# A change to a kernel

A Trainium2 kernel in raw Bass. Each change is traced through the code before it is run; then its result is given, and at the end why.

## The inputs

From the reference program:

~~~python
D_MODEL = 1024
BATCH = 1
SEQ = 256
DEPTH = 2
HEAD_DIM = 64
N_HEADS = D_MODEL // HEAD_DIM
MIX_WIDTH = N_HEADS * HEAD_DIM
N_MIXERS = 3
Q_BLOCK = 128
ROPE_THETA = 10000.0
EPS = 1e-6
NEG_INF = -1e30
BIG = 1e30
SCALE = HEAD_DIM ** -0.5
NSA_KV_HEADS = 4
NSA_CMP_LEN = 32
NSA_CMP_STRIDE = 16
NSA_SLC_LEN = 64
NSA_TOPK = 16
NSA_WINDOW = 512
NSA_Q_BLOCK = 64
A_IN = MIX_WIDTH + 6 * NSA_KV_HEADS * HEAD_DIM + 3 * N_HEADS + MIX_WIDTH
SWA_KV_HEADS = 2
SWA_WINDOW = 128
B_IN = MIX_WIDTH + 2 * SWA_KV_HEADS * HEAD_DIM + MIX_WIDTH
C_IN = 3 * MIX_WIDTH + N_HEADS + MIX_WIDTH
DEPTH_2 = 1
CHUNK = 64
N_META = 16
QBLK = 128
SB_HEADS = 8
SB_HEAD_DIM = D_MODEL // SB_HEADS
DF_HEADS = 8
DF_HEAD_DIM = D_MODEL // (2 * DF_HEADS)
SB_W = SB_HEADS * SB_HEAD_DIM
DF_QK_W = DF_HEADS * 2 * DF_HEAD_DIM
DF_V_W = DF_HEADS * 2 * DF_HEAD_DIM
IN_W = 3 * SB_W + 2 * DF_QK_W + DF_V_W
D_FF = -(-(8 * D_MODEL) // (3 * 256)) * 256
_drawn_inputs = setup_inputs
def setup_inputs(seed=0):
    out = dict(first_inputs(seed))
    for name, value in second_inputs(seed + 1).items():
        if name != "x":
            out[name + "_2"] = value
    return out
def setup_inputs(seed=0):
    import zlib
    import numpy as np
    out = dict(_drawn_inputs(seed))
    spreads = {}
    factors = {'norm_gains': 6.056,
     'a_q_gain': 8.0,
     'a_k_gain': 8.0,
     'a_cmp_pos': 3.177,
     'b_q_gain': 8.0,
     'b_k_gain': 8.0,
     'b_sinks': 64.0,
     'b_gate_2': 22.488,
     'lam_q1_2': 24.248,
     'subln_g_2': 71.064,
     'meta_2': 8.0,
     'norm_mix_g_2': 8.0,
     'w_gate_2': 4.451,
     'lam_k1_2': 7.657,
     'lam_q2_2': 8.0,
     'lam_k2_2': 8.0,
     'w_br_sb_2': 5.866,
     'norm_ffn_g_2': 8.0,
     'w_ffn_gate_2': 3.647,
     'w_ffn_up_2': 3.422,
     'w_ffn_down_2': 3.42}
    for name, (base, spread) in spreads.items():
        noise = np.random.default_rng([zlib.crc32(name.encode()), seed]).standard_normal(out[name].shape)
        drawn = base * np.exp(spread * noise) if base else spread * noise
        out[name] = jnp.asarray(drawn.astype(out[name].dtype))
    for name, factor in factors.items():
        out[name] = (out[name] * factor).astype(out[name].dtype)
    return out
~~~

## The kernel

This version passes the check below. Parts that the changes do not touch are left out, as marked.

~~~python
from contextlib import ExitStack
import numpy as np
import concourse.bass as bass
from concourse import mybir
F = mybir.dt.float32
R = mybir.dt.float32r
B16 = mybir.dt.bfloat16
I32 = mybir.dt.int32
ACT = mybir.ActivationFunctionType
ALU = mybir.AluOpType
X = mybir.AxisListType.X
P = 128
D = 1024
T = 256
KT = D // P
HD = 64
NH = 16
EPS = 1e-6
NEG = -1e30
META = 16
MP = 32
D_FF = 2816
FFP = D_FF // 256
CMP = 15
RAW = 3
RING = 4
SLOT = 1024
COL = (0, P + MP)
W_H = 2 * P + MP + P
KEYS = 2 * P + MP
# ... lines 31 to 37 left out
    for tt in range(2):
# ... lines 39 to 56 left out
def weight_plan(w):
    chunks = []
    first = {}
# ... lines 60 to 67 left out
        for half in range(2):
            add(name, v[:, 4 * half:4 * half + 4, c0:c0 + width], 4, width, 2, "rows")
    def out_panels(name, m, first=(0, 512)):
        v = m.rearrange("(a p) n -> p a n", p=P)
        for half in range(2):
# ... lines 73 to 110 left out
    tm("ffn", w["w_ffn_gate"], 0)
    tm("ffn", w["w_ffn_up"], 0)
    for p in range(2, FFP):
        fm("ffn", w["w_ffn_gate"], 256 * p)
        fm("ffn", w["w_ffn_up"], 256 * p)
        for q in range(0 if p == 2 else p - 1, p):
            add("ffn", down[:, 2 * q:2 * q + 2, :], 2, D, 2, "rows")
    add("ffn", down[:, 2 * FFP - 2:2 * FFP, :], 2, D, 2, "rows")
    return chunks, first, count[0]
def program(nc, io, out):
    chunks, first, NSUB = weight_plan(io)
    sub_of = []
# ... lines 123 to 128 stand in the diff
        raw = sb("raw", [P, RAW, 2 * SLOT])
        w_hi = sb("w_hi", [P, RING, SLOT], R)
        w_lo = sb("w_lo", [P, RING, SLOT], R)
        h = sb("h", [P, 2, KT, W_H], R)
        h_hi, h_lo = h[:, 0], h[:, 1]
        o1_hi = sb("o1_hi", [P, KT, T], R)
        o1_lo = sb("o1_lo", [P, KT, T], R)
        o2 = sb("o2", [P, 2, KT, T], R)
        o2_hi, o2_lo = o2[:, 0], o2[:, 1]
        ar = sb("ar", [P, 14848])
        xres = sb("xres", [P, 2, D])
        xn = sb("xn", [P, 2 * D])
# ... lines 141 to 150 left out
        ps = [pairs[i // 2][:, i % 2, :] for i in range(8)]
        S = {}
# ... lines 153 to 181 left out
        kT_pos = ar[:, 8192:10752].rearrange("p (k n) -> p k n", k=2)[:, :, 1024:1280]
# ... lines 183 to 197 left out
        sv = ar[:, 4352:7424].rearrange("p (t n) -> p t n", t=3)
# ... lines 199 to 205 left out
        fin_g = ar[:, 11776:12800]
        fin_y = ar[:, 0:2048].rearrange("p (t n) -> p t n", t=2)
        sm = small
        st_ss = sm[:, 744:760].rearrange("p (n t h) -> p n t h", n=4, t=2)
        st_var, st_rs = sm[:, 8:16], sm[:, 16:24]
# ... lines 211 to 229 left out
        osd = sm[:, 672:720]
# ... lines 231 to 241 left out
        gain_row = tmp[:, 0:D]
        def q8(tt, p):
            return qr[:, tt, 512 * p:512 * p + 512].rearrange("p (h d) -> p h d", d=HD)
        def rawsub(s):
            n, j = sub_of[s]
            view, a, b, subs, how, s0 = chunks[n]
            t = raw[:, n % RAW, 0:a * b].rearrange("p (a b) -> p a b", a=a)
            if how == "rows":
                return t[:, j * a // subs:(j + 1) * a // subs, :], a // subs, b
            return t[:, :, j * b // subs:(j + 1) * b // subs], a, b // subs
        def split(ring, s):
# ... lines 253 to 260 stand in the diff
        SKB = (0, 1, 2, 0, 1, 2, 0, 2)
        def tok(part, kt):
            return (h_hi, h_lo)[part][:, kt, 0:2 * COL[1]].rearrange("p (a b) -> p a b", b=COL[1])[:, :, 0:P]
        def both_parts(kt):
            return h[:, :, kt, 0:2 * COL[1]].rearrange("p i (a b) -> p i a b", b=COL[1])[:, :, :, 0:P]
# ... lines 266 to 291 left out
        def pt_wide(j, u):
            return NJ - NJ // 3 + 2 * j + u + 1
        def tbank(phase, e):
# ... lines 295 to 300 stand in the diff
            sp.dma_start(xres[:, 0, :], xd[:, 0, :]).then_inc(S["ld_x0"], 16)
            def rows(dst, src):
                sp.dma_start(dst, src).then_inc(S["ld_rows"], 16)
            def weights(n):
                view, a, b, subs, how, s0 = chunks[n]
# ... lines 306 to 309 left out
            sp.dma_start(xres[:, 1, :], xd[:, 1, :]).then_inc(S["ld_x1"], 16)
            rows(rows_in[0:8], io["norm_mix_g"].rearrange("l (a p) -> (l a) p", p=P))
            rows(rows_in[8:24], io["b_gate"].rearrange("l (a p) -> (l a) p", p=P))
            rows(rows_in[24:56], io["a_cmp_pos"].rearrange("o k (a b) d -> (o k a) (b d)", b=2))
# ... lines 314 to 332 left out
            for n in range(5, len(chunks)):
                if n == 23:
                    sp.wait_ge(S["ot_lo"], 4)
                    sp.dma_start(meta_in, io["meta"]).then_inc(S["ld_meta"], 16)
# ... lines 337 to 339 left out
                if n == len(chunks) - 20:
                    sp.wait_ge(S["d_pv"], 8)
                    sp.dma_start(fin_g, io["norm_final_g"].partition_broadcast(P)).then_inc(S["ld_fin"], 16)
            outd = out.rearrange("b (t p) d -> p (b t) d", p=P)
            for tt in range(2):
                sp.wait_ge(S["fin"], tt + 1)
                sp.dma_start(outd[:, tt, 512:D], fin_y[:, tt, 512:D]).then_inc(S["stored"], 16)
            sp.wait_ge(S["stored"], 64)
        @block.tensor
        def _(pe):
# ... lines 350 to 353 left out
            def three(o, lh, ll, rh, rl, start, stop):
                mm(o, lh, rh, start=start, stop=False)
                mm(o, lh, rl, start=False, stop=False)
                return mm(o, ll, rh, start=False, stop=stop)
            def meta_rows(o, both, rh, rl, start, stop):
                mm(o, both, rh, start=start, stop=False)
                return mm(o, both, rl, start=False, stop=stop)
            def tm_half(s, j, kt, xh_, xl_, banks, width=512, k_first=0, k_last=KT - 1, free=None):
                wh, wl = split(w_hi, s), split(w_lo, s)
# ... lines 363 to 371 left out
            def tm_panel(name_s, xh_, xl_, banks, width=512, rows=2, first_q=0, last_q=None):
                for q in range(first_q, KT // rows if last_q is None else last_q):
# ... lines 374 to 377 left out
                    last.then_inc(S["sub_used"], 1)
            def fm_tile(s, rhs_h, rhs_l, o):
                weights_ready(s)
                wh, wl = split(w_hi, s), split(w_lo, s)
                for kt in range(KT):
                    last = three(o, wh[:, kt, :], wl[:, kt, :], rhs_h(kt), rhs_l(kt), kt == 0, kt == KT - 1)
                last.then_inc(S["sub_used"], 1)
            def wide_tile(s, both, rhs_h, o):
                weights_ready(s)
                wh, wl = split(w_hi, s), split(w_lo, s)
                for kt in range(KT):
# ... lines 389 to 391 left out
                    if kt == KT - 2:
                        mm(o[:, 0:T], wl[:, kt + 1, :], rhs_h(kt + 1), start=False, stop=False, skip_group_check=True)
                last.then_inc(S["sub_used"], 1)
            hx = lambda t: lambda kt: [t[:, kt, COL[i]:COL[i] + P] for i in range(2)]
            hxm = lambda t: lambda kt: [t[:, kt, COL[0]:COL[0] + P], t[:, kt, COL[1]:COL[1] + P], h_hi[:, kt, KEYS:KEYS + P]]
            ox = lambda t: lambda kt: [t[:, kt, P * i:P * i + P] for i in range(2)]
            hq = lambda part: lambda kt: tok(part, kt)
            hk = lambda t: lambda kt: t[:, kt, 0:KEYS]
            om = lambda t: lambda kt: t[:, kt, :]
            def norm_transposes(n, tt):
                for half in range(2):
                    pe.wait_ge(S["n_xn"], 4 * n + 2 * tt + half + 1)
                    for j in range(4):
                        a = D * tt + P * (4 * half + j)
# ... lines 406 to 437 stand in the diff
                    if e >= (4 if phase else 8):
                        pe.wait_ge(S["tq_dve"], 12 if phase else e - 7)
                    for j, t in enumerate(src):
# ... lines 441 to 453 left out
            def attention(z0):
                def scores(j):
# ... lines 456 to 464 left out
                    rows = b[:, :].rearrange("p (r n) -> p r n", n=w)
# ... lines 466 to 492 left out
                def pv(j):
# ... lines 494 to 501 left out
                    for br in brs:
                        for kt in range(qt + 1):
                            for i, h in enumerate(heads):
                                lo, c = 64 * (h % 2), T * (h // 2 % 2) + P * qt
# ... lines 506 to 525 left out
            def wide_attention(z0, s_out):
                n = len(WIDE)
                def scores(j):
# ... lines 529 to 538 left out
                    for u in range(2):
                        rows = b[:, u, :].rearrange("p (r n) -> p r n", n=w)
# ... lines 541 to 566 left out
                def pv(j):
# ... lines 568 to 574 left out
                    for i in range(len(heads) // 2):
                        for kt in range(qt + 1):
                            for u in range(2):
                                h = heads[2 * i + u]
                                lo, c = 64 * u, T * (h // 2 % 2) + P * qt
# ... lines 580 to 604 left out
            def out_first(s0, q):
# ... lines 606 to 610 left out
                last.then_inc(S["sub_used"], 1)
            def out_projection(n, ready, base, step, s0, x, hi_lo):
                th, tl = hi_lo
                for q in range(4):
# ... lines 615 to 625 left out
                    last.then_inc(S["sub_used"], 1)
                def rows(q, tt):
                    s = s0 + 4 + q
                    wh, wl = split(w_hi, s), split(w_lo, s)
                    for j in range(2):
                        kt = 4 + 2 * (q % 2) + j
                        last = three(ps[2 * (q // 2) + tt][:, :], x(th)(kt)[tt], x(tl)(kt)[tt], wh[:, j, :], wl[:, j, :], False, kt == KT - 1)
                    return last
                for q in range(4):
                    if q < 2:
                        pe.wait_ge(S[ready], base + step * (q + 3))
                    weights_ready(s0 + 4 + q)
                    last = rows(q, 0)
                    if q % 2:
                        last.then_inc(S["o_ps"], 1)
                for q in range(4):
# ... lines 642 to 647 stand in the diff
            pe.wait_ge(S["ld_rows"], 48)
            nc.tensor.transpose(ps[7][:, 0:56], rows_in, ident[0:56, 0:56]).then_inc(S["gcol_ps"], 1)
            tm_panel(first["a_q"] + 4, hx(h_hi), hx(h_lo), (2, 3))
            tm_panel(first["a_c"], hx(h_hi), hx(h_lo), (4, 5))
            pe.wait_ge(S["gcol_sb"], 1)
            tm_panel(first["a_s"], hx(h_hi), hx(h_lo), (6, 7))
            pe.wait_ge(S["rp_free"], 6)
            pe.wait_ge(S["rp_act"], 6)
            pe.wait_ge(S["rp_c"], 2)
            head_transposes(0, 0, k_tiles(0, 4) + k_tiles(1, 4))
            tm_panel(first["a_w"], hx(h_hi), hx(h_lo), (4, 5))
# ... lines 659 to 665 stand in the diff
                    mm(ps[2][0:48, 0:T], both[:, kt, 0:48], tok(1, kt), start=False, stop=False, skip_group_check=True)
                o = mm(ps[2][0:96, 0:T], both[:, kt, :], tok(0, kt), start=kt == 0, stop=last)
                if not last:
                    mm(ps[2][0:48, 0:T], both[:, kt, 0:48], tok(1, kt), start=False, stop=False, skip_group_check=True)
            o.then_inc(S["sub_used"], 1)
# ... lines 671 to 714 left out
            wh, wl = split(w_hi, za + 5), split(w_lo, za + 5)
# ... lines 716 to 718 left out
            last.then_inc(S["sub_used"], 1)
# ... lines 720 to 740 left out
            pe.wait_ge(S["n_lo"], 12)
# ... lines 742 to 747 left out
            def z_scores(quad, hh):
# ... lines 749 to 754 left out
                rows = b[:, :].rearrange("p (a n) -> p a n", n=T)
# ... lines 756 to 876 left out
            def d_scores(h):
# ... lines 878 to 883 left out
                for a, w, q in ((0, 160, 0), (160, 288, P)):
                    for c in range(2):
                        lo = 64 * c
# ... lines 887 to 955 left out
                fm_tile(first["br_df"] + f, om(o2_hi), om(o2_lo), ps[f % 4][:, 0:T])
# ... lines 957 to 962 left out
            a_hi = o2_hi[:, :, :].rearrange("p a n -> p (a n)").rearrange("p (i f n) -> p i f n", i=4, f=2)
            a_lo = o2_lo[:, :, :].rearrange("p a n -> p (a n)").rearrange("p (i f n) -> p i f n", i=4, f=2)
# ... lines 965 to 972 left out
            def down(p, s):
                pe.wait_ge(S["f_lo"], max(p + 1, 2))
                for f in range(2):
                    weights_ready(s + f)
                    wh, wl = split(w_hi, s + f), split(w_lo, s + f)
                    for tt in range(2):
                        for half in range(2):
                            lh, ll = (t[:, p % 2, f, P * tt:P * tt + P] for t in (a_hi, a_lo))
                            last = three(ps[4 + 2 * tt + half][:, :], lh, ll, wh[:, 0, 512 * half:512 * half + 512],
                                         wl[:, 0, 512 * half:512 * half + 512], p == 0 and f == 0, False)
                    last.then_inc(S["sub_used"], 1)
# ... lines 984 to 994 left out
                for q in range(0 if p == 2 else p - 1, p):
                    down(q, s)
                    s += 2
# ... lines 998 to 1011 stand in the diff
            A = nc.scalar.activation
            def split_hi_to(n):
                while nxt[0] < min(n, NSUB):
# ... lines 1015 to 1022 stand in the diff
                if n:
                    act.wait_ge(S["x_new"], 4 * n - 4 + 2 * tt + half + 1)
                elif half == 0:
                    act.wait_ge(S[f"ld_x{tt}"], 16)
                A(ps[2 * half + tt][:, :], xres[:, tt, 512 * half:512 * half + 512], ACT.Square, scale=float(D) ** -0.5, accum_out=st_ss[:, n, tt, half:half + 1])\
                    .then_inc(S["n_sq"], 1)
            def norm_hi(n, tt):
                for half in range(2):
                    act.wait_ge(S["n_tr"], 4 * n + 2 * tt + half + 1)
# ... lines 1032 to 1047 stand in the diff
                if v_dst is not None:
                    i = nc.scalar.copy(v_dst, v_src)
                    if nq == 0:
                        i.then_inc(S["rp_act"], 1)
# ... lines 1052 to 1055 left out
                A(tmp[:, 1024:1024 + nq], ps[bank][:, 0:nq], ACT.Square).then_inc(S["rp_act"], 1)
# ... lines 1057 to 1064 left out
            def q_hi(e, tt, half):
                act.wait_ge(S["tq_ps"], e + 1)
                b = tbank(0, e)[:, :].rearrange("p (a n) -> p a n", a=4)
                for u, (lo, inc) in enumerate(((0, "act"), (64, "tq_hi"))):
                    nc.scalar.copy(q_st[lo:lo + 64, 4 * half:4 * half + 4, u, P * tt:P * tt + P], b[lo:lo + 64]).then_inc(S[inc], 1)
# ... lines 1070 to 1077 left out
            def z_tanh(phase, z0, f):
                act.wait_ge(S["sub_used"], z0 + f + 1)
                A(zs[:, f, :], z_bank(phase, f)[:, 0:T], ACT.Tanh, scale=0.5).then_inc(S["z_t"], 1)
# ... lines 1081 to 1085 left out
            def attention(z0):
                for j in range(NJ + LAG + 2):
# ... lines 1088 to 1090 left out
                    if 0 <= v < NJ and v % 3 != 2:
# ... lines 1092 to 1095 left out
                        nc.scalar.copy(xn[:, 512 * k:512 * k + 512], ps[4 + k][:, :]).then_inc(S["pt_sb"], 1)
# ... lines 1097 to 1107 left out
                    if j == 1:
                        act.wait_ge(S["cm_sub"], 1)
                        A(pc, pc, ACT.Exp).then_inc(S["cm_exp"], 1)
# ... lines 1111 to 1114 left out
            def wide_attention(z0):
                n = len(WIDE)
                for j in range(n + LAGW + 3):
# ... lines 1118 to 1120 left out
                    if 0 <= v < n:
                        for u in range(2):
# ... lines 1123 to 1125 left out
                            nc.scalar.copy(xn[:, 1024 * (v % 2) + 512 * u:1024 * (v % 2) + 512 * u + 512], ps[4 + u]).then_inc(S["pt_sb"], 1)
                    if j < n:
# ... lines 1128 to 1136 left out
                        for u in range(2):
                            for i in range(nb):
                                r = c + nb * u + i
                                A(t[:, 512 * u + w * i:512 * u + w * i + w], b[:, u, w * i:w * i + w], ACT.Exp, bias=nmax[:, r:r + 1],
                                  accum_out=sums[:, r:r + 1]).then_inc(S["p_exp" if i == nb - 1 else "act"], 1)
# ... lines 1142 to 1165 left out
            s0 = first["a_q"]
# ... lines 1167 to 1326 left out
            A(lam[:, 2:4], lam[:, 0:2], ACT.Exp).then_inc(S["lam"], 1)
            def df_squares(h):
                act.wait_ge(S["d_o"], h + 1)
                for tt in range(2):
# ... lines 1331 to 1333 left out
                    A(xn[:, 1280:1280 + P], odf[:, tt, P * h:P * h + P], ACT.Square, accum_out=osd[:, n:n + 1]).then_inc(S["odn_sq"], 1)
            for u in range(16):
# ... lines 1336 to 1341 left out
                A(t[:, 0:160], b[:, 0:160], ACT.Exp, bias=nmax[:, 2 * u:2 * u + 1], accum_out=sums[:, 2 * u:2 * u + 1]).then_inc(S["act"], 1)
                A(t[:, 160:448], b[:, 160:448], ACT.Exp, bias=nmax[:, 2 * u + 1:2 * u + 2], accum_out=sums[:, 2 * u + 1:2 * u + 2]).then_inc(S["d_p"], 1)
                split_hi_to(first["gate"] + u + RING)
                act.wait_ge(S["sub_used"], first["gate"] + u + 1)
                if u == 0:
                    act.wait_ge(S["pool"], 1)
                A(gth[:, u, :], ps[u % 2][:, 0:T], ACT.Tanh, scale=0.5, bias=hbias[:, u:u + 1]).then_inc(S["gt_t"], 1)
# ... lines 1349 to 1364 left out
            a_hi = o2_hi[:, :, :].rearrange("p a n -> p (a n)")
            split_hi_to(s + 7)
            act.wait_ge(S["sub_used"], s + 4)
            for tt in range(2):
                A(ffa[:, tt, :], ps[tt][:, :], ACT.Tanh, scale=0.5).then_inc(S["f_t"], 1)
                split_hi_to(s + 8 + tt)
            s += 8
            for p in range(2, FFP):
                split_hi_to(s + 1 + RING)
                act.wait_ge(S["sub_used"], s + 2)
# ... lines 1375 to 1378 left out
                A(ffa[:, p % 2, :], tmp[:, 0:512], ACT.Tanh, scale=0.5).then_inc(S["f_t"], 1)
                if p == 2:
                    for half in range(2):
                        act.wait_ge(S["f_tr"], half + 1)
                        nc.scalar.copy(a_hi[:, 512 * half:512 * half + 512], ps[4 + half][:, :]).then_inc(S["f_hi"], 1)
                split_hi_to(s + 3 + RING)
                act.wait_ge(S["sub_used"], s + 4)
                nc.scalar.copy(tmp[:, 512:1024].rearrange("p (f n) -> p f n", f=2), pairs[1][:, :, T:2 * T]).then_inc(S["f_c"], 1)
                act.wait_ge(S["f_a"], 2 * p + 2)
                act.wait_ge(S["sub_used"], s + 6 if p == 2 else s)
                nc.scalar.copy(a_hi[:, 512 * (p % 2):512 * (p % 2) + 512], ffa[:, 2 + p % 2, :]).then_inc(S["f_hi"], 1)
# ... lines 1390 to 1400 stand in the diff
                A(fin_y[:, tt, 0:512], fin_y[:, tt, 0:512], ACT.Copy, scale=osd[:, 34 + tt:35 + tt]).then_inc(S["fin_a"], 1)
                act.wait_ge(S["fin_a"], tt + 1)
                act.dma_start(outd[:, tt, 0:512], fin_y[:, tt, 0:512]).then_inc(S["stored"], 16)
        @block.vector
        def _(dve):
# ... lines 1406 to 1408 left out
            def link(ins):
                chain[0] += 1
                ins.then_inc(S["dve"], 1)
                dve.wait_ge(S["dve"], chain[0])
            def split_lo_to(n):
# ... lines 1414 to 1421 stand in the diff
                for half in range(2):
                    dve.wait_ge(S["n_hi"], 4 * n + 2 * tt + half + 1)
# ... lines 1424 to 1434 stand in the diff
                    a = 512 * half
                    V.scalar_tensor_tensor(out=xn[:, D * tt + a:D * tt + a + 512], in0=xres[:, tt, a:a + 512], scalar=st_rs[:, c:c + 1],
                                           in1=gain_row[:, a:a + 512], op0=ALU.mult, op1=ALU.mult).then_inc(S["n_xn"], 1)
            def rope_item(i, done_act, bank, heads, tab, tt, out, norm_i):
                w = heads * HD
                dve.wait_ge(S["rp_act"], done_act)
                if norm_i is not None:
# ... lines 1442 to 1444 left out
                    V.tensor_scalar(rp_va[:, 0:heads], rp_ss[:, 0:heads], 1.0 / HD, EPS, ALU.mult, ALU.add).then_inc(S["rp_sum"], 1)
# ... lines 1446 to 1456 left out
                done = "rp_c" if norm_i is None else "rp_raw"
                V.tensor_tensor(out, a, b, ALU.add).then_inc(S[done], 1)
                dve.wait_ge(S[done], tt + 1 if norm_i is None else norm_i + 1)
            def q_lo(e, tt, half):
                dve.wait_ge(S["tq_hi"], e - 3)
                b = tbank(0, e)[:, :].rearrange("p (a n) -> p a n", a=4)
                for u, (lo, to) in enumerate(((0, 64), (64, 0))):
                    dst = q_st[to:to + 64, 4 * half:4 * half + 4, u, P * tt:P * tt + P]
                    hi_ = q_st[lo:lo + 64, 4 * half:4 * half + 4, u, P * tt:P * tt + P]
                    V.tensor_tensor(dst, b[lo:lo + 64], hi_.bitcast(F), ALU.subtract).then_inc(S["tq_dve" if u else "dve"], 1)
# ... lines 1467 to 1476 left out
            def meta_tokens():
                dve.wait_ge(S["m_ps"], 1)
                V.tensor_tensor(mt, ps[5][:, 0:P].rearrange("p (a n) -> p a n", a=KT), bc(gcol[:, 0:8], [P, KT, META], 2), ALU.mult).then_inc(S["m_mt"], 1)
            def meta_halves():
                dve.wait_ge(S["m_mt"], 1)
                keys = [t[:, :, P:P + MP].rearrange("p a (r n) -> p a r n", n=META) for t in (h_hi, h_lo)]
                rows = h_hi[:, :, KEYS:KEYS + P].rearrange("p a (r i n) -> p a r i n", i=2, n=META)
                link(V.tensor_copy(keys[0], bc(mt, [P, KT, 2, META], 2)))
                V.tensor_tensor(keys[1], bc(mt, [P, KT, 2, META], 2), keys[0].bitcast(F), ALU.subtract).then_inc(S["m_h"], 1)
                V.tensor_copy(rows[:, :, :, 0], bc(mt, [P, KT, 4, META], 2)).then_inc(S["m_h"], 1)
# ... lines 1487 to 1502 left out
            def attention(z0):
# ... lines 1504 to 1539 left out
                for j in range(NJ + LAG + 3):
# ... lines 1541 to 1544 left out
                    if 1 <= j <= 2:
                        z_gate(0, 5 + j)
                    if j == 16:
# ... lines 1548 to 1554 stand in the diff
                    if 0 <= v < NJ and v % 3 == 2:
                        dve.wait_ge(S["pt_ps"], v + 1)
                        dve.wait_ge(S["pv"], v - 1)
                        V.tensor_copy(xn[:, 512 * (v % 2):512 * (v % 2) + 512], ps[4 + v % 2][:, :]).then_inc(S["pt_dve"], 1)
                    q = quad_at(j)
                    if q is not None:
# ... lines 1561 to 1565 left out
                    if q is not None:
# ... lines 1567 to 1617 left out
            def residual(n, s0, tt, half):
                if tt == 0:
                    dve.wait_ge(S["o_ps"], 2 * n - 2 + half + 1)
                else:
                    dve.wait_ge(S["sub_used"], s0 + 6 + 2 * half)
                xx = xres[:, tt, 512 * half:512 * half + 512]
# ... lines 1624 to 1647 stand in the diff
            dve.wait_ge(S["ld_pos"], 16)
            dve.wait_ge(S["ld_cst"], 16)
            link(V.tensor_copy(posf, pos_i[:, :]))
# ... lines 1651 to 1656 left out
            c2 = float(np.array([int(np.float32(two_pi - c1).view(np.uint32)) & 0xFFFFF000], np.uint32).view(np.float32)[0])
            c3 = float(two_pi - c1 - c2)
            dve.wait_ge(S["n_lo"], 4)
# ... lines 1660 to 1674 left out
            V.memset(st_var[:, 0:1], 0.0).then_inc(S["staged"], 1)
# ... lines 1676 to 1687 left out
            dve.wait_ge(S["cm_pos"], 1)
            V.tensor_copy(kT_pos[:, :, 0:32:2], gcol[:, 24:56].rearrange("p (k l) -> p k l", k=2)).then_inc(S["cm_posw"], 1)
# ... lines 1690 to 1933 left out
            for h in range(10):
# ... lines 1935 to 1955 left out
                if 1 <= h <= 8:
# ... lines 1957 to 1960 left out
                    V.tensor_copy(xn[:, 640 * (v % 2):640 * (v % 2) + 384], ps[4][:, 0:384]).then_inc(S["d_wt"], 1)
                    V.tensor_copy(xn[0:MP, 640 * (v % 2) + 384:640 * (v % 2) + 640], ps[5][0:MP, 0:T]).then_inc(S["d_wt"], 1)
# ... lines 1963 to 1970 left out
            def br_sb_gated(f):
                dve.wait_ge(S["sub_used"], first["br_sb"] + f + 1)
# ... lines 1973 to 1988 left out
            for f in range(10):
                if f < 8:
                    split_lo_to(first["br_df"] + f + RING)
                    dve.wait_ge(S["sub_used"], first["br_df"] + f + 1)
# ... lines 1993 to 2000 left out
            a_hi = o2_hi[:, :, :].rearrange("p a n -> p (a n)")
            a_lo = o2_lo[:, :, :].rearrange("p a n -> p (a n)")
# ... lines 2003 to 2008 left out
            dve.wait_ge(S["sub_used"], s + 8)
# ... lines 2010 to 2017 left out
            for p in range(2, FFP):
# ... lines 2019 to 2024 left out
                if p == 2:
                    for half in range(2):
                        dve.wait_ge(S["f_hi"], half + 1)
                        V.tensor_tensor(a_lo[:, 512 * half:512 * half + 512], ps[4 + half][:, :], a_hi[:, 512 * half:512 * half + 512].bitcast(F),
# ... lines 2029 to 2035 left out
                dve.wait_ge(S["f_hi"], p + 1)
                V.tensor_tensor(a_lo[:, 512 * (p % 2):512 * (p % 2) + 512], ffa[:, 2 + p % 2, :], a_hi[:, 512 * (p % 2):512 * (p % 2) + 512].bitcast(F),
                                ALU.subtract).then_inc(S["f_lo"], 1)
# ... lines 2039 to 2055 stand in the diff
                V.tensor_scalar(fin_y[:, tt, 512:D], fin_y[:, tt, 512:D], osd[:, 34 + tt:35 + tt], None, ALU.mult).then_inc(S["fin"], 1)
        @block.gpsimd
        def _(pool):
            G = nc.gpsimd
            def rstd(dst, var, wait, count, done):
                pool.wait_ge(S[wait], count)
                n = var.shape[-1]
# ... lines 2063 to 2071 stand in the diff
                if i:
                    pool.wait_ge(S["rp_out"], i)
                rstd(rp_rs[:, 0:heads], rp_va[:, 0:heads], "rp_sum", i + 1, "rp_rstd")
                pool.wait_ge(S["rp_rstd"], i + 1)
# ... lines 2076 to 2078 left out
                G.tensor_tensor(out, out, r, ALU.mult).then_inc(S["rp_out"], 1)
            def weigh():
                for j, (qt, heads, brs) in enumerate(JOBS):
# ... lines 2082 to 2084 left out
                    G.tensor_tensor(t, t, bc(facs[:, c:c + nb], [P, nb, P * (qt + 1)], 2), ALU.mult).then_inc(S["p_ready"], 1)
            def weigh_wide():
                for j, (qt, heads) in enumerate(WIDE):
                    nb, c = 4 // (qt + 1), 8 * (j % 4)
                    pool.wait_ge(S["p_fac"], NJ + j + 1)
                    for u in range(2):
                        t = p_buf[j % 3][:, 512 * u:512 * u + 512].rearrange("p (r n) -> p r n", r=nb)
                        G.tensor_tensor(t, t, bc(facs[:, c + nb * u:c + nb * u + nb], [P, nb, P * (qt + 1)], 2), ALU.mult).then_inc(S["p_ready"], 1)
            def load_gain(n, row, wait, count):
                pool.wait_ge(S[wait], count)
                G.dma_start(gain_row, row.partition_broadcast(P)[:, 0]).then_inc(S[f"ld_gain{n}"], 16)
            G.memset(kT_pos, 0.0).then_inc(S["cm_pos"], 1)
# ... lines 2097 to 2101 left out
            G.tensor_copy(msk[:, :], ar[:, 0:2 * P]).then_inc(S["conv"], 1)
            G.tensor_copy(crr[:, :], ar[:, G_TRI:G_END]).then_inc(S["conv"], 1)
# ... lines 2104 to 2118 left out
            G.tensor_scalar(hbias, gcol[:, 8:24], 0.5, None, ALU.mult).then_inc(S["half_bias"], 1)
            pool.wait_ge(S["ld_misc"], 96)
            pool.wait_ge(S["half_bias"], 1)
            G.tensor_scalar(sub_g[:, :], sub_g[:, :], 0.8, None, ALU.mult).then_inc(S["pool"], 1)
            for h in range(13):
                if h < 8:
                    if h >= 2:
                        pool.wait_ge(S["d_ps"], 2 * (h - 1))
                    G.tensor_scalar(id_slope[:, h % 2, :], ident, -(2.0 ** -(h + 1)), None, ALU.mult).then_inc(S["idsl"], 1)
# ... lines 2128 to 2145 left out
def kernel(**inputs):
# ... lines 2147 to 2152 left out
    for name, source in _INS.items():
# ... lines 2154 to 2157 left out
        io[name] = nc.dram_tensor(f"in_{name}", a.shape, _mybir.dt.from_np(a.dtype), kind="ExternalInput").ap()
    for name, a in zip(("c_keep", "c_stage"), shape_constants()):
        arrays[f"in_{name}"] = a
        io[name] = nc.dram_tensor(f"in_{name}", a.shape, _mybir.dt.from_np(a.dtype), kind="ExternalInput").ap()
# ... lines 2162 to 2165 left out
~~~

## The check

Each version is built for the chip and then run in the instruction-level simulator with its race detector on. The run must end, and the outputs must be finite and agree with the reference within bounds. A version can fail by a data race, a semaphore race, a deadlock, NaN or inf, wrong values, a read of memory that it has not written, or a refusal by the build. The simulator fills memory that was never written with NaN and refuses most reads of bytes that still belong to an earlier tile. The race detector takes semaphore waits and drains, with what follows from them, as order. Queue order serves between TensorE's matmuls and transposes, except in the row-tile case below; on another engine it does not order a compute instruction's write after an earlier compute instruction's read, whatever the distance. It also counts as data races, when nothing orders them, two engines on one PSUM bank and 32-partition quadrant, reads included; two matmuls from different row tiles of one tiling mode into one bank and quadrant; and two Pool instructions in which different Q7 cores both read or both write the same 16 partitions, the cores being counted from each operand's start partition. A wait on an engine's compute instruction covers its earlier compute instructions. Most reads of SBUF or PSUM bytes last written under another tensor's name are refused, padding included.

## Change 1, to the kernel above

~~~diff
--- before.py
+++ after.py
@@ -123,6 +123,11 @@
     for n, (view, a, b, subs, how, s0) in enumerate(chunks):
         for j in range(subs):
             sub_of.append((n, j))
+    guest = {first[n] + i: i for n in ("b_q", "sv", "ffn") for i in range(2)}
+    order = [s for s in range(NSUB) if s not in guest]
+    slot = {s: k % RING for k, s in enumerate(order)}
+    before = {s: order[k - RING] for k, s in enumerate(order) if k >= RING}
+    before[first["ffn"]] = first["br_df"] + 7
     with ExitStack() as ctx:
         def sb(name, shape, dt=F):
             return ctx.enter_context(nc.sbuf_tensor(name, shape, dt))
@@ -253,8 +258,10 @@
             _, a, b = rawsub(s)
             if s == first["a_gl"]:
                 lo = 0 if ring is w_hi else 48
-                return w_hi[:, s % RING, 0:2 * a * b].rearrange("p (a b) -> p a b", a=a)[:, :, lo:lo + b]
-            return ring[:, s % RING, 0:a * b].rearrange("p (a b) -> p a b", a=a)
+                return w_hi[:, slot[s], 0:2 * a * b].rearrange("p (a b) -> p a b", a=a)[:, :, lo:lo + b]
+            if s in guest:
+                return o2[:, 0 if ring is w_hi else 1].rearrange("p a n -> p (a n)")[:, SLOT * guest[s]:SLOT * guest[s] + a * b].rearrange("p (a b) -> p a b", a=a)
+            return ring[:, slot[s], 0:a * b].rearrange("p (a b) -> p a b", a=a)
         def zb_log(hh):
             return tmp[:, 384 * hh:384 * hh + (384 if hh < 4 else T)]
         ZB = (3, 4, 6, 7, 5)
@@ -295,6 +302,7 @@
             return ps[(6, 7, 4, 5, 4, 5)[e] if phase else (0, 1, 2, 3, 6, 7, 4, 5, 6, 7, 4, 5)[e]]
         def z_bank(phase, f):
             return ps[6 + f % 2 if phase and f >= 3 else f % 2]
+        LAST = ((0, 0, 512), (0, 512, 512), (1, 0, 512), (1, 512, 256), (1, 768, 256))
         @block.sync
         def _(sp):
             xd = io["x"].rearrange("b (t p) d -> p (b t) d", p=P)
@@ -406,32 +414,35 @@
                         last = nc.tensor.transpose(ps[4 + 2 * tt + half][:, P * j:P * j + P], xn[:, a:a + P], ident)
                     last.then_inc(S["n_tr"], 1)
             def first_panel(n, name_s, banks, meta=None):
-                x_ = [hx(h_hi), hx(h_lo)] if meta is None else [hxm(h_hi), hxm(h_lo)]
                 def rows(q, i):
-                    s = name_s + q
-                    wh, wl = split(w_hi, s), split(w_lo, s)
+                    wh, wl = split(w_hi, name_s + q), split(w_lo, name_s + q)
+                    o = ps[banks[i]][:, :]
+                    c = COL[i]
+                    if q % 2 == 0:
+                        pe.wait_ge(S["n_hi"], 4 * n + 2 * i + q // 2 + 1)
+                    for j in range(2):
+                        for k, w in enumerate((wh, wl)):
+                            mm(o, h_hi[:, 2 * q + j, c:c + P], w[:, j, :], start=q + j + k == 0, stop=False)
+                    if q % 2 == 0:
+                        pe.wait_ge(S["n_lo"], 4 * n + 2 * i + q // 2 + 1)
+                    for j in range(2):
+                        last = mm(o, h_lo[:, 2 * q + j, c:c + P], wh[:, j, :], start=False, stop=q == 3 and j == 1)
+                    return last
+                def meta_part(q):
+                    wh, wl = split(w_hi, name_s + q), split(w_lo, name_s + q)
                     for j in range(2):
                         kt = 2 * q + j
-                        o = ps[banks[i]][:, :]
-                        if i < 2:
-                            last = three(o, x_[0](kt)[i], x_[1](kt)[i], wh[:, j, :], wl[:, j, :], kt == 0, kt == KT - 1)
-                        else:
-                            last = meta_rows(o, x_[0](kt)[i], wh[:, j, :], wl[:, j, :], kt == 0, kt == KT - 1)
-                    return last
+                        meta_rows(ps[banks[2]][:, :], h_hi[:, kt, KEYS:KEYS + P], wh[:, j, :], wl[:, j, :], kt == 0, kt == KT - 1)
                 for q in range(4):
                     weights_ready(name_s + q)
-                    if q % 2 == 0:
-                        pe.wait_ge(S["n_lo"], 4 * n + q // 2 + 1)
                     rows(q, 0)
                     if meta is not None:
                         if q == 0:
                             pe.wait_ge(S[meta], 3)
-                        rows(q, 2)
+                        meta_part(q)
                     if q == (2 if n else 1):
                         norm_transposes(n, 1)
                 for q in range(4):
-                    if q % 2 == 0:
-                        pe.wait_ge(S["n_lo"], 4 * n + 2 + q // 2 + 1)
                     rows(q, 1).then_inc(S["sub_used"], 1)
             def head_transposes(e0, phase, srcs):
                 for e, src in enumerate(srcs, e0):
@@ -642,6 +653,9 @@
                     rows(q, 1).then_inc(S["sub_used"], 1)
                     if q == 2:
                         norm_transposes(n, 0)
+            pe.wait_ge(S["cm_pos"], 1)
+            for i in range(9):
+                mm(ps[7][:, 0:T], kT_pos[:, 0, 0:P], kT_pos[:, 1, :], start=True, stop=True)
             pe.wait_ge(S["ld_cst"], 16)
             norm_transposes(0, 0)
             first_panel(0, first["a_q"], (0, 1))
@@ -659,7 +673,7 @@
             s = first["a_gl"]
             weights_ready(s)
             pe.wait_ge(S["tq_c"], 4)
-            both = w_hi[:, s % RING, 0:96 * KT].rearrange("p (a b) -> p a b", a=KT)
+            both = w_hi[:, slot[s], 0:96 * KT].rearrange("p (a b) -> p a b", a=KT)
             for kt in range(KT):
                 last = kt == KT - 1
                 if last:
@@ -998,14 +1012,14 @@
             pe.wait_ge(S["f_lo"], FFP)
             weights_ready(s)
             weights_ready(s + 1)
-            for tt in range(2):
-                for half in range(2):
-                    for f in range(2):
-                        lh, ll = (t[:, (FFP - 1) % 2, f, P * tt:P * tt + P] for t in (a_hi, a_lo))
-                        wh, wl = split(w_hi, s + f), split(w_lo, s + f)
-                        last = three(ps[4 + 2 * tt + half][:, :], lh, ll, wh[:, 0, 512 * half:512 * half + 512],
-                                     wl[:, 0, 512 * half:512 * half + 512], False, f == 1)
-                    last.then_inc(S["fin_ps"], 1)
+            for k, (tt, a, w) in enumerate(LAST):
+                for f in range(2):
+                    lh, ll = (t[:, (FFP - 1) % 2, f, P * tt:P * tt + P] for t in (a_hi, a_lo))
+                    wh, wl = split(w_hi, s + f), split(w_lo, s + f)
+                    o = ps[4 + 2 * tt + a // 512][:, a % 512:a % 512 + w]
+                    for x, y in ((lh, wh), (lh, wl), (ll, wh)):
+                        last = mm(o, x, y[:, 0, a:a + w], start=False, stop=f == 1 and x is ll, skip_group_check=k == 4)
+                last.then_inc(S["fin_ps"], 1)
         @block.scalar
         def _(act):
             nxt = [0]
@@ -1015,8 +1029,8 @@
                     s = nxt[0]
                     c = sub_of[s][0]
                     act.wait_ge(S[f"raw{c % RAW}"], 16 * (c // RAW + 1))
-                    if s >= RING:
-                        act.wait_ge(S["sub_used"], s - RING + 1)
+                    if s in before:
+                        act.wait_ge(S["sub_used"], before[s] + 1)
                     nc.scalar.copy(split(w_hi, s), rawsub(s)[0]).then_inc(S["hi_ready"], 1)
                     nxt[0] += 1
             def norm_stats(n, tt, half):
@@ -1032,16 +1046,14 @@
                     nc.scalar.copy(h_hi[:, 4 * half:4 * half + 4, COL[tt]:COL[tt] + P], ps[4 + 2 * tt + half][:, :].rearrange("p (a n) -> p a n", a=4))\
                         .then_inc(S["n_hi"], 1)
             def norm_stage(n, s0):
-                split_hi_to(s0 + 4 + RING)
+                split_hi_to(s0 + 10)
                 norm_stats(n, 0, 0)
                 norm_stats(n, 0, 1)
-                split_hi_to(s0 + 4 + RING + 1)
+                split_hi_to(s0 + 12)
+                norm_hi(n, 0)
                 norm_stats(n, 1, 0)
-                split_hi_to(s0 + 4 + RING + 2)
-                norm_hi(n, 0)
-                split_hi_to(s0 + 4 + RING + 3)
                 norm_stats(n, 1, 1)
-                split_hi_to(s0 + 4 + RING + 4)
+                split_hi_to(s0 + 13)
                 norm_hi(n, 1)
             def head_item(done, bank, nq, v_dst, v_src, nth, free_need):
                 act.wait_ge(S["sub_used"], done)
@@ -1390,11 +1402,10 @@
                 s += 8 if p == 2 else 6
             split_hi_to(NSUB)
             outd = out.rearrange("b (t p) d -> p (b t) d", p=P)
-            for tt in range(2):
-                for half in range(2):
-                    act.wait_ge(S["x_new"], 13 + 2 * tt + half)
-                    A(xn[:, D * tt + 512 * half:D * tt + 512 * half + 512], xres[:, tt, 512 * half:512 * half + 512], ACT.Square, scale=float(D) ** -0.5,
-                      accum_out=osd[:, 44 + 2 * tt + half:45 + 2 * tt + half]).then_inc(S["fin_sq"], 1)
+            for k, (tt, a, w) in enumerate(LAST):
+                act.wait_ge(S["x_new"], 13 + k)
+                A(xn[:, D * tt + a:D * tt + a + w], xres[:, tt, a:a + w], ACT.Square, scale=float(D) ** -0.5, accum_out=osd[:, 36 + k:37 + k])\
+                    .then_inc(S["fin_sq"], 1)
             for tt in range(2):
                 act.wait_ge(S["fin_x"], 2 * tt + 1)
                 act.wait_ge(S["fin_rstd"], tt + 1)
@@ -1414,8 +1425,8 @@
                 while nxt[0] < min(n, NSUB):
                     s = nxt[0]
                     dve.wait_ge(S["hi_ready"], s + 1)
-                    if s >= RING:
-                        dve.wait_ge(S["sub_used"], s - RING + 1)
+                    if s in before:
+                        dve.wait_ge(S["sub_used"], before[s] + 1)
                     V.tensor_tensor(split(w_lo, s), rawsub(s)[0], split(w_hi, s).bitcast(F), ALU.subtract).then_inc(S["lo_ready"], 1)
                     nxt[0] += 1
             def norm_lo(n, tt):
@@ -1424,11 +1435,14 @@
                     c = COL[tt]
                     V.tensor_tensor(h_lo[:, 4 * half:4 * half + 4, c:c + P], ps[4 + 2 * tt + half][:, :].rearrange("p (a n) -> p a n", a=4),
                                     h_hi[:, 4 * half:4 * half + 4, c:c + P].bitcast(F), ALU.subtract).then_inc(S["n_lo"], 1)
+            def norm_sum(n, tt):
+                c = 2 * n + tt
+                dve.wait_ge(S["n_sq"], 4 * n + 2 * tt + 2)
+                V.tensor_scalar(st_var[:, c:c + 1], st_ss[:, n, tt, 0:1], st_ss[:, n, tt, 1:2], EPS, ALU.add, ALU.add).then_inc(S["n_ss"], 1)
             def norm_apply(n, tt):
                 c = 2 * n + tt
-                if tt == 0:
-                    dve.wait_ge(S["n_sq"], 4 * n + 2)
-                    V.tensor_scalar(st_var[:, c:c + 1], st_ss[:, n, 0, 0:1], st_ss[:, n, 0, 1:2], EPS, ALU.add, ALU.add).then_inc(S["n_ss"], 1)
+                if tt == 0 or n == 0:
+                    norm_sum(n, tt)
                 dve.wait_ge(S[f"ld_gain{n}"], 16)
                 dve.wait_ge(S["n_rstd"], 2 * n + tt + 1)
                 for half in range(2):
@@ -1548,7 +1562,7 @@
                         head_tables(4, 2)
                     if j < 4:
                         (compressed_sums, compressed_shift, compressed_factors, compressed_weights)[j]()
-                    if j == 5:
+                    if j == 6:
                         dve.wait_ge(S["cm_pt"], 1)
                         V.tensor_copy(pcT, ps[7][:, :]).then_inc(S["cm_ptsb"], 1)
                     v = j - LAG
@@ -1624,24 +1638,25 @@
                 V.scalar_tensor_tensor(out=xx, in0=ps[2 * half + tt][:, :], scalar=0.5, in1=xx, op0=ALU.mult, op1=ALU.add)\
                     .then_inc(S["x_new"], 1)
             def norm_stage(n, s0):
-                split_lo_to(s0 + 4 + RING)
+                split_lo_to(s0 + 10)
                 residual(n, s0, 0, 0)
                 residual(n, s0, 0, 1)
                 norm_apply(n, 0)
+                split_lo_to(s0 + 11)
                 residual(n, s0, 1, 0)
-                split_lo_to(s0 + 4 + RING + 1)
                 norm_lo(n, 0)
                 residual(n, s0, 1, 1)
-                split_lo_to(s0 + 4 + RING + 3)
+                split_lo_to(s0 + 12)
+                norm_sum(n, 1)
                 norm_apply(n, 1)
-                split_lo_to(s0 + 4 + RING + 4)
+                split_lo_to(s0 + 13)
                 norm_lo(n, 1)
             V.memset(mhalf, -0.5).then_inc(S["conv"], 1)
             V.memset(sm[:, 540:604], 0.0).then_inc(S["conv"], 1)
             norm_apply(0, 0)
             split_lo_to(1)
             norm_lo(0, 0)
-            split_lo_to(2)
+            split_lo_to(3)
             norm_apply(0, 1)
             split_lo_to(4)
             norm_lo(0, 1)
@@ -2039,17 +2054,30 @@
                 s += 8 if p == 2 else 6
             split_lo_to(NSUB)
             dve.wait_ge(S["ld_fin"], 16)
-            for tt in range(2):
-                for half in range(2):
-                    a = 512 * half
-                    xx = xres[:, tt, a:a + 512]
-                    dve.wait_ge(S["fin_ps"], 2 * tt + half + 1)
-                    V.scalar_tensor_tensor(out=xx, in0=ps[4 + 2 * tt + half][:, :], scalar=0.5, in1=xx, op0=ALU.mult, op1=ALU.add).then_inc(S["x_new"], 1)
-                    dve.wait_ge(S["x_new"], 13 + 2 * tt + half)
-                    V.tensor_tensor(fin_y[:, tt, a:a + 512], xx, fin_g[:, a:a + 512], ALU.mult).then_inc(S["fin_x"], 1)
-                dve.wait_ge(S["fin_sq"], 2 * tt + 2)
-                V.tensor_scalar(osd[:, 32 + tt:33 + tt], osd[:, 44 + 2 * tt:45 + 2 * tt], osd[:, 45 + 2 * tt:46 + 2 * tt], EPS, ALU.add, ALU.add)\
-                    .then_inc(S["fin_sum"], 1)
+            def x_last(k):
+                tt, a, w = LAST[k]
+                dve.wait_ge(S["fin_ps"], k + 1)
+                xx = xres[:, tt, a:a + w]
+                V.scalar_tensor_tensor(out=xx, in0=ps[4 + 2 * tt + a // 512][:, a % 512:a % 512 + w], scalar=0.5, in1=xx, op0=ALU.mult, op1=ALU.add)\
+                    .then_inc(S["x_new"], 1)
+            def gained(tt, half, done):
+                a = 512 * half
+                dve.wait_ge(S["x_new"], done)
+                V.tensor_tensor(fin_y[:, tt, a:a + 512], xres[:, tt, a:a + 512], fin_g[:, a:a + 512], ALU.mult).then_inc(S["fin_x"], 1)
+            for half in range(2):
+                x_last(half)
+                gained(0, half, 13 + half)
+            dve.wait_ge(S["fin_sq"], 2)
+            V.tensor_scalar(osd[:, 32:33], osd[:, 36:37], osd[:, 37:38], EPS, ALU.add, ALU.add).then_inc(S["fin_sum"], 1)
+            x_last(2)
+            x_last(3)
+            x_last(4)
+            gained(1, 0, 15)
+            dve.wait_ge(S["fin_sq"], 4)
+            link(V.tensor_scalar(osd[:, 41:42], osd[:, 38:39], osd[:, 39:40], EPS, ALU.add, ALU.add))
+            dve.wait_ge(S["fin_sq"], 5)
+            V.tensor_scalar(osd[:, 33:34], osd[:, 40:41], osd[:, 41:42], None, ALU.add).then_inc(S["fin_sum"], 1)
+            gained(1, 1, 17)
             for tt in range(2):
                 dve.wait_ge(S["fin_rstd"], tt + 1)
                 dve.wait_ge(S["fin_x"], 2 * tt + 2)
@@ -2063,9 +2091,6 @@
                 G.tensor_tensor(dst, var, mhalf[0:var.shape[0], 0:n], ALU.pow).then_inc(S[done], 1)
             def norm_rstd(n, tt):
                 c = 2 * n + tt
-                if tt:
-                    pool.wait_ge(S["n_sq"], 4 * n + 4)
-                    G.tensor_scalar(st_var[:, c:c + 1], st_ss[:, n, tt, 0:1], st_ss[:, n, tt, 1:2], EPS, ALU.add, ALU.add).then_inc(S["n_ss"], 1)
                 pool.wait_ge(S["n_ss"], c + 1)
                 G.tensor_tensor(st_rs[:, c:c + 1], st_var[:, c:c + 1], mhalf[:, 0:1], ALU.pow).then_inc(S["n_rstd"], 1)
             def head_rstd(i, heads, out):
~~~

### Trace

1. The hunks, in order.
 - Weight plan: `guest` names subs 0 and 1 of b_q, sv and ffn; `order`, `slot`, `before` renumber the rest of the ring.
 - `split`: guests live in `o2`, the others at `slot[s]`.
 - `LAST`: five pieces of the final output, PSUM banks 4 to 7.
 - `first_panel`: waits on `n_hi`, then `n_lo`; meta rows become `meta_part`.
 - PE start: nine matmuls from `kT_pos` into `ps[7]`.
 - `both` for a_gl: `slot[s]`.
 - PE tail: five pieces, five `fin_ps` increments.
 - ACT/DVE split waits: `before[s]+1`.
 - ACT `norm_stage`: new split counts, `norm_hi(n,0)` earlier.
 - ACT tail: five squares into `osd[:,36:41]`.
 - DVE: `norm_sum`; `pcT` copy at `j == 6`; stage order; `split_lo_to(3)`; tail `x_last`/`gained`.
 - Pool: the tt=1 variance sum is gone.

2. Ring renumbering. Before b_q, `slot[s]` equals `s % RING`. With s0 the first sub of an out projection, s0+8 and s0+9 are guests, so s0+10 has `order[k-4]` = s0+4 and waits `sub_used >= s0+5`; s0+11 waits s0+6, s0+12 waits s0+7, s0+13 waits s0+8; s0+14 goes back to s-4 (s0+10). The slot and the awaited reader agree, as both come from k. Each wait is equal to or weaker than the former s-4, so this map adds no cycle.

3. Guests in `o2`. `o2[:, 0]` flattens to 8*256 = 2048 values; `SLOT*guest[s]` is 0 or 1024, and a row sub is 2*512 = 1024. It fits, and the dtype is R, as in the ring. For ffn, `before[first["ffn"]] = first["br_df"] + 7` waits `sub_used` up to br_df+8, after the last `fm_tile(... om(o2_hi), om(o2_lo) ...)`; ffn+1 follows on the same engine behind that wait. The later `a_hi` copies into the same bytes come after ACT's waits on `sub_used` well past ffn+1. For b_q and sv there is no `sub_used` wait of their own in `split_hi_to`; whether `o2` has another user then lies in left-out lines.

4. `first_panel`. For q=0, i=0, n=1: wait `n_hi >= 5`, four matmuls with `h_hi` kt 0,1; then `n_lo >= 5` and two with `h_lo`. At q=2 the waits are 6, and kt 4 to 7 are the second half. For i=1 they are 7 and 8. `start=q + j + k == 0` is true once per bank, `stop` once at q=3, j=1.
 Can the junk write of `norm_stats` meet these banks? If `banks` is (0,1), as in the printed call, bank 0 was last touched by `norm_stats(n,0,0)`, before `norm_hi(n,0)` on ACT through `n_sq`, `n_rstd`, `n_xn`, `n_tr`. Bank 1 is likewise behind `norm_hi(n,1)`. Closed for that call; the others' banks are left out.

5. Stage order. ACT: split to s0+10, stats (0,0),(0,1), split to s0+12 (needs `sub_used >= s0+6`, which PE gives by `rows(1,1)`), `norm_hi(n,0)`, stats (1,0),(1,1), split to s0+13, `norm_hi(n,1)`. PE's `norm_transposes(n,0)` after q=2 needs `n_xn` from DVE's `norm_apply(n,0)`, which needs only tt=0 residuals and stats. `first_panel` reaches `norm_transposes(n,1)` at q=2 with sub s0+10, split by both engines beforehand. No loop.

6. `norm_sum`. For n=0 `norm_apply` calls it for both tt; for n>0, tt=1, `norm_stage` calls it. `n_ss` reaches c+1 in order, now all from DVE, and Pool waits `n_ss >= c+1` before its pow. The wait `n_sq >= 4n+4` is what Pool had. Closed.

7. Warm-up matmuls. Operands are `kT_pos`, filled by `G.memset(kT_pos, 0.0).then_inc(S["cm_pos"], 1)`, and PE waits for it. Both operands are fp32, output 256 columns in `ps[7]`. DVE later writes `kT_pos[:, :, 0:32:2]`: does that race with these reads? DVE earlier waits `n_lo >= 4`, behind `n_hi`, `n_tr`, and PE transposes issued after the warm-up; the Trainium skill states that matmuls complete in program order. Closed.

8. The `j == 6` copy and `split_lo_to(3)`. The PE consumer of `cm_ptsb` and ACT's opening order are left out; nothing printed shows a cycle.

9. PE tail. `LAST` gives k=0: bank 4; k=1: bank 5; k=2: bank 6; k=3 is (1,512,256): bank 4+2+1 = 7, columns 0 to 255; k=4 is (1,768,256): 768//512 = 1, bank 7 again, columns 256 to 511. Each piece does six matmuls and then `last.then_inc(S["fin_ps"], 1)`. PE has no wait between k=3 and k=4. `start=False` throughout keeps the sums; `x is ll` is true only for the third pair, so `stop` comes once per piece.

10. DVE tail against it. `x_last(3)` does `dve.wait_ge(S["fin_ps"], k + 1)`, that is 4, and then reads `ps[4 + 2 * tt + a // 512][:, a % 512:a % 512 + w]` = `ps[7][:, 0:256]` on all 128 partitions. `fin_ps` reaches 4 at the end of k=3. PE's k=4 matmuls write `ps[7][:, 256:512]` on the same 128 partitions.
 Is there another edge? Before `x_last(3)`, DVE waits `fin_ps >= 3`, `fin_sq >= 2` and `x_new` values up to 14; none comes from k=4. The count 5 is first awaited in `x_last(4)`, after the read. In the other direction PE waits on nothing from DVE after `f_lo >= FFP`. So the read and the k=4 writes are unordered.
 Disjoint columns do not help: the Trainium skill, on PSUM, says that two engines on one bank and 32-partition quadrant collide whatever the address, and that disjoint columns were measured to raise the error. The replaced code had one increment per bank, after that bank's last matmul, so it never had this overlap.

11. Rest of the tail. `x_new` goes 13 to 17, matched by ACT's `13 + k`; `gained(1, 1, 17)` waits for both halves of the second bank. The squares land in `osd[:,36:41]`, and columns 38 to 40 sum through the linked `osd[:,41:42]`. `fin_sum` counts 1 and 2, in order. These close.

12. Weighing. Slots, norm waits and statistics close on the printed lines; unseen users of `o2` and the `pcT` step stay open but show no fault. The split of bank 7 into two pieces leaves DVE reading it while PE may write it, with no wait either way on any schedule. A PSUM bank conflict, reported as a data race in the final projection, is the forecast.

Verdict before the run: it fails with a data race (chance of passing: 4 in 100).

### Result

The version failed with a data race.

~~~text
PsumBankConflict: PSUM bank conflict (core 0): DVE READ(banks3) and the earlier PE WRITE(banks3) both use PSUM bank 7, partitions 0-31, and nothing orders them: the earlier instruction is PE instruction #4854 and engine DVE is only synchronized with PE instructions through #4848.
Prior Instruction I-6017 :  PE Matmult out=[dt.float32@banks3_set+768:[[1024, 128], [1, 256]]] in=[dt.float32r@w_hi_set+2816:[[4096, 128], [1, 256]], dt.float32r@o2_set+2432:[[4096, 128], [1, 128]]] start_tensor_calc=False stop_tensor_calc=True tile_size=(128, 128) tile_position=(0, 0)  update:S[fin_ps]++1
Current Instruction I-9560 : DVE TensorScalarPtr wait:S[fin_ps]>=4 out=[dt.float32@xres_set+1536:[[2048, 128], [1, 256]]] in=[dt.float32@banks3_set+512:[[1024, 128], [1, 256]], 0.5, dt.float32@xres_set+1536:[[2048, 128], [1, 256]]] op0=AluOpType.mult reverse0=False op1=AluOpType.add reverse1=False apply_transpose=False is_tensor_scalar_addr=False is_scalar_tensor_tensor=True is_tensor_tensor_scan=False negate_second_output=False  update:S[x_new]++1
~~~

## Trying a fix

Step 10 holds. PE #4854 ends piece k=4 (`banks3_set+768`); DVE's read at `+512` waits `fin_ps` 4, which covers only #4848, six matmuls earlier. Both bank 7 reads have to wait for 5; this keeps all five `LAST` pieces.

~~~diff
--- before.py
+++ after.py
@@ -2057,5 +2057,5 @@
             def x_last(k):
                 tt, a, w = LAST[k]
-                dve.wait_ge(S["fin_ps"], k + 1)
+                dve.wait_ge(S["fin_ps"], k + 1 if k < 3 else len(LAST))
                 xx = xres[:, tt, a:a + w]
                 V.scalar_tensor_tensor(out=xx, in0=ps[4 + 2 * tt + a // 512][:, a % 512:a % 512 + w], scalar=0.5, in1=xx, op0=ALU.mult, op1=ALU.add)\
~~~

`x_last(3)` now starts after the fifth `fin_ps` increment, behind every write to bank 7, and PE waits for nothing from DVE there, so no cycle arises. Counts stay 5 for `fin_ps` and 17 for `x_new`. Pieces 0 to 2 keep one bank each. The remaining risk is a fault after this point: the squares in `osd[:, 36:41]`, their linked sum or the last stores. Those counts close on the printed lines. Chance of passing: 91 in 100.

The patched version passed the check.

The run confirms that waiting for the fifth increment in `x_last(3)` is enough and shows no second fault; the patched version was not run on a chip. The patch cures the fault: both reads of bank 7 now follow all its writes. It gives up the overlap of `x_last(3)` with the k=4 matmuls. The five pieces stay. Another place to mend is PE: a wait for `x_new` 16 before k=4.

## Why change 1 failed

The PSUM page of the Trainium skill states the rule: two engines may not touch one bank and 32-partition quadrant at once, disjoint columns included. Before the change, `fin_ps` rose once per bank, after that bank's last matmul, so each DVE read followed every write to its bank.

A chip would be harmed if the accesses overlap: the page reports `PSUM_COLLISION` and wrong read data.

The trace in hindsight. The forecast of the trace was right, and steps 9 and 10 decided it.

Step 10 says too much in "PE waits on nothing from DVE after `f_lo >= FFP`": `weights_ready(s)` and `weights_ready(s + 1)` follow that wait, and the `w_lo` parts they guard are written by DVE. The body of `weights_ready` is left out, but both calls stand before k=0 and likely concern only DVE work done before `x_last(3)`. They do not order the k=4 writes after the read, and the conclusion stands.

Step 2's "Each wait is equal to or weaker than the former s-4" fits the ring map and also the added entry `before[first["ffn"]] = first["br_df"] + 7`. The eight subs of c_out lie between br_df and ffn, so that entry waits for sub ffn-9, which is weaker than ffn-4. The passing run shows no cycle from it.

Step 5 says that `norm_apply(n,0)` "needs only tt=0 residuals and stats". It also waits for `ld_gain{n}`, the gain row that Pool loads behind a wait whose arguments are left out. The passing run shows no cycle there either.

Steps 3, 4 and 8 rested partly on left-out lines: other users of `o2`, the other `banks`, the `cm_ptsb` consumer. The first message stops at the PSUM conflict; the patched version leaves those parts alone and passes, which settles them for the check.

To carry over. When an accumulation in one PSUM bank is split into pieces with separate increments, check that no other engine reads or writes that bank and 32-partition quadrant while TensorE may still write there; disjoint columns do not separate them.
